# A change to a kernel

A Trainium2 kernel in raw Bass. Each change is traced through the code before it is run; then its result is given, and at the end why.

## The inputs

From the reference program:

~~~python
D_MODEL = 1024
BATCH = 1
SEQ = 256
DEPTH = 2
N_MIXERS = 2
N_RWKV = (DEPTH + N_MIXERS - 1) // N_MIXERS
N_NSA = DEPTH // N_MIXERS
N_VRES = N_RWKV - 1
NORM_EPS = 1e-6
MLP_HIDDEN = 4 * D_MODEL
RWKV_HEAD_DIM = 64
RWKV_HEADS = D_MODEL // RWKV_HEAD_DIM
RWKV_GN_EPS = 64e-5
LORA_DECAY = max(32, int(round(1.8 * D_MODEL ** 0.5 / 32)) * 32)
LORA_ICLR = max(32, int(round(1.8 * D_MODEL ** 0.5 / 32)) * 32)
LORA_VRES = max(32, int(round(1.3 * D_MODEL ** 0.5 / 32)) * 32)
LORA_GATE = max(32, int(round(0.6 * D_MODEL ** 0.8 / 32)) * 32)
NSA_HEAD_DIM = 64
NSA_HEADS = D_MODEL // NSA_HEAD_DIM
NSA_KV_HEADS = NSA_HEADS // 4
NSA_GROUP = NSA_HEADS // NSA_KV_HEADS
CMP_BLOCK = 32
CMP_STRIDE = 16
CMP_HIDDEN = 2 * NSA_HEAD_DIM
SLC_BLOCK = 64
N_SELECT = 16
WINDOW = 512
Q_BLOCK = 64
SEL_BIG = 1e9
NSA_Q_COLS = NSA_HEADS * NSA_HEAD_DIM
NSA_KV_COLS = NSA_KV_HEADS * NSA_HEAD_DIM
NSA_IN_COLS = NSA_Q_COLS + 6 * NSA_KV_COLS + 3 * NSA_HEADS
~~~

The reference program's inputs, by name, type and shape:

~~~text
x: float32 [1, 256, 1024]
mix_norm: float32 [2, 1024]
mlp_norm: float32 [2, 1024]
mlp_w1: float32 [2, 1024, 4096]
mlp_w2: float32 [2, 4096, 1024]
rwkv_mu: float32 [1, 6, 1024]
rwkv_w_in: float32 [1, 1024, 3072]
rwkv_w0: float32 [1, 1024]
rwkv_w1: float32 [1, 1024, 64]
rwkv_w2: float32 [1, 64, 1024]
rwkv_a0: float32 [1, 1024]
rwkv_a1: float32 [1, 1024, 64]
rwkv_a2: float32 [1, 64, 1024]
rwkv_v0: float32 [0, 1024]
rwkv_v1: float32 [0, 1024, 32]
rwkv_v2: float32 [0, 32, 1024]
rwkv_g1: float32 [1, 1024, 160]
rwkv_g2: float32 [1, 160, 1024]
rwkv_k_k: float32 [1, 1024]
rwkv_k_a: float32 [1, 1024]
rwkv_r_k: float32 [1, 16, 64]
rwkv_ln_w: float32 [1, 1024]
rwkv_ln_b: float32 [1, 1024]
rwkv_w_out: float32 [1, 1024, 1024]
nsa_w_in: float32 [1, 1024, 2608]
nsa_cmp_pe: float32 [1, 2, 32, 64]
nsa_cmp_w1: float32 [1, 2, 2048, 128]
nsa_cmp_w2: float32 [1, 2, 128, 64]
nsa_q_norm: float32 [1, 64]
nsa_k_norm: float32 [1, 3, 64]
nsa_w_out: float32 [1, 1024, 1024]
~~~

## The kernel

This version passes the check below. Parts that the changes do not touch are left out, as marked.

~~~python
import math
from contextlib import ExitStack
import concourse.bass as bass
import numpy as np
from concourse import mybir
P = 128
D = 1024
T = 256
FT = D // P
TT = T // P
HID = 4 * D
HT = HID // P
HD = 64
H = D // HD
C = 64
# ... lines 16 to 19 left out
GRP = H // HKV
# ... lines 21 to 23 left out
NG = 3 * H
# ... lines 25 to 29 left out
SLOPES = [2.0 ** (-8.0 * (h + 1) / H) for h in range(H)]
# ... lines 31 to 33 left out
def constants():
# ... lines 35 to 37 left out
    same = (s // SUB) == (t // SUB)
    same32 = (s // (2 * SUB)) == (t // (2 * SUB))
    tt = np.arange(C)[None, :]
    cols = {
# ... lines 42 to 50 left out
        "hsel": np.arange(3 * H - 2)[None, :] == (H - 2 + i // HD)[:, None],
        "chunk": np.broadcast_to(np.arange(T)[None, :] % C != 0, (P, T)),
# ... lines 53 to 59 left out
    adc = np.empty((P, TT, H, 16))
    for q in range(TT):
        d = (q * P + i)[:, None] - end[None, :]
        d = np.where((d >= 0) & (np.arange(16) < NB)[None, :], d, FAR)
        for h in range(H):
# ... lines 65 to 69 left out
    at, off = {}, 0
    for n, v in cols.items():
        at[n] = (off, v.shape[1])
# ... lines 73 to 77 left out
for _n, _w in (("ident", P), ("mean", P), ("pair", P), ("center", P), ("gmask", 2 * C), ("lmask16", C), ("lmask32", C),
               ("lmask64", C), ("eye64", C), ("hsel", 3 * H - 2), ("chunk", T),
               ("dist", P * TT * (TT + 1) // 2), ("adc", TT * H * 16), ("unit", P), ("shift", P), ("last", 2)):
# ... lines 81 to 83 left out
def rwkv_nsa_trunk(nc, t, out):
# ... lines 85 to 91 left out
    def place(name, shape, off=None, dt=f32):
        size = 4 * int(np.prod(shape[1:]))
        if off is None:
            off = base[0]
            base[0] = (off + size + 63) // 64 * 64
        return nc.alloc_sbuf_tensor_at(name, shape, dt, offset=off)
# ... lines 98 to 102 left out
    cst = place("cst", [P, kept])
    par = place("par", [P, 144])
    tiny = place("tiny", [P, 8])
# ... lines 106 to 108 left out
    BLK = 4 * FT * T
    blk = base[0]
    off = lambda n, b=0: blk + n * BLK + b
    misc = blk + 16 * BLK
# ... lines 113 to 131 left out
    hg0 = place("hg0", [P, T], misc + 128)
    hg1 = place("hg1", [P, T], misc + 128 + 4 * T)
# ... lines 134 to 143 left out
    kkr = place("kkr", [P, 2, C], misc + 4224)
    AR = place("AR", [P, FT, NCH, 2, C], off(7))
    BK = place("BK", [P, FT, NCH, 2, C], off(9))
    UV = place("UV", [P, NCH, D], off(4))
    BKT = place("BKT", [P, NCH, D], off(0))
    Gs = [place(f"Gs{n}", [P, FT, NCH, 2 * C], off([14, 12][n])) for n in range(2)]
    NP_ = 8
    NPAIR = FT * NCH // NP_ // 2
    DP = [place(f"DP{n}", [P, NP_, 2, C], off(12 + n)) for n in range(2)]
    LT = [place(f"LT{n}", [P, NP_, C], off(12 + n, 4096)) for n in range(2)]
    E32 = [place(f"E32{n}", [P, NP_, C], off(14 + n)) for n in range(2)]
    E64 = [place(f"E64{n}", [P, NP_, C], off(14 + n, 4096)) for n in range(2)]
    INV = {"L": 1, "sq1": 2, "sq2": 3, "add2": 4, "sq3": 5, "add3": 6, "add4": 7, "m32a": 8, "m32b": 9,
           "m64a": 10, "m64b": 11}
    NINV, NDVE, NACT, NPOOL = 11, 13, 5, 2
    Lr = [place(f"Lr{n}", [P, NP_, C], off(6, 2048 * n)) for n in range(2)]
    Rinv = place("Rinv", [P, FT * NCH, C], off(3))
    PC = place("PC", [P, FT, NCH], misc)
    rst = place("rst", [H, 2 * C], off(1, 6144))
    XS = [place(f"XS{n}", [P, FT // 2, 2, C], misc + 128 + 2048 * n) for n in range(2)]
    STt = [place(f"STt{n}", [P, FT // 2, C], roots + 1024 * n) for n in range(2)]
    ST = [[place(f"ST{n}{b}", [P, FT // 2, C], misc + 4224 + 2048 * n + 1024 * b) for b in range(2)] for n in range(2)]
    spread = place("spread", [P, D], misc + 8320)
    YQ = place("YQ", [P, FT, C], off(6))
    YC = place("YC", [P, FT, C], off(6, 2048))
    YF = [place(f"YF{n}", [P, FT, C], off(6, 4096 + 2048 * n)) for n in range(2)]
    yh = place("yh", [P, FT, T], off(9), r32)
    yl = place("yl", [P, FT, T], off(10), r32)
    hh = place("hh", [P, HT, T], off(0), r32)
    hl = place("hl", [P, HT, T], off(4), r32)
    rl = place("rl", [P, 2, 2, T], off(8))
    s2 = place("s2", [P, 2, 2, T], off(8, 4096))
    sqn = place("sqn", [P, FT, T], off(8))
    cw1 = place("cw1", [P, 2, CB // 2, P], off(9))
    cw2 = place("cw2", [P, 2, 2, HD], off(14))
    gw = place("gw", [P, FT, NG], off(14, 1024))
    perow = place("perow", [2 * CB, 2, HD], off(14, 2560))
    pec = place("pec", [P, 2 * CB], off(14, 3072))
    Qn = place("Qn", [P, FT, T], off(1))
    kv = place("kv", [P, 4, 2, T], off(2))
    vt = place("vt", [P, 2, TT, NKV], off(3))
    gat = place("gat", [P, TT, NG], off(3, 4096))
    kcm = place("kcm", [P, HKV, 2, 16], off(7, 6144))
    hid = place("hid", [P, HKV * 16], off(3, 4864))
    gu = place("gu", [P, 2, HKV * 16], off(3, 5376))
    hpad = place("hpad", [P, HKV, 4, 32], off(3, 5888))
    kd = place("kd", [P, 2, HKV, T], off(4))
    Zc = place("Zc", [P, 2, CB // 2, HKV * 16], off(5))
    ksq = place("ksq", [P, 2, 2, T], off(6))
    ht = place("ht", [P, P], off(6, 4096))
# ... lines 194 to 200 stand in the diff
    rqT = place("rqT", [H, T], misc + 5248)
    vblk = place("vblk", [P, HKV, 4 * HD], off(7))
    Sc = place("Sc", [P, TT, H, 32], off(8))
    PcT = place("PcT", [P, TT, HKV, P], off(8, 4096))
    csm = place("csm", [P, 4, TT, H], off(7, 4096))
    SB = [place(f"SB{n}", [P, 4, T], o) for n, o in enumerate([off(0), off(0, 4096), off(11), off(11, 4096)])]
    PT = place("PT", [P, 2, 4, TT, P], off(5))
    qss = place("qss", [P, FT, T], off(0))
    nmx = place("nmx", [P, 4, 4], off(7, 5120))
    den = place("den", [P, TT, 2, H], off(7, 5376))
    cof = place("cof", [P, TT, 2, H], off(7, 5888))
    otok = place("otok", [P, TT, D], off(9))
    ps = ctx.enter_context(nc.psum_tensor("ps", [P, 8, 512], f32))
    def cc(name, p0=0, p1=P):
        o, w = CONST_AT[name]
        return cst[p0:p1, o:o + w]
    names = ["mix0", "mix1", "mlp0", "mlp1", "mu0", "mu1", "mu2", "mu3", "mu4", "mu5", "w0", "a0",
             "k_k", "k_a", "r_k", "ln_w", "ln_b"]
    pcol = {n: FT * i for i, n in enumerate(names)}
    for i, n in enumerate(["qn", "kn0", "kn1", "kn2"]):
        pcol[n] = FT * len(names) + i
    NPAR = FT * len(names) + 4
    def pv(name, k=0):
        return par[:, pcol[name] + k:pcol[name] + k + 1]
    def kview(w):
        return w.rearrange("(k p) n -> p k n", p=P)
    w_in, w_o = kview(t["rwkv_w_in"][0]), kview(t["rwkv_w_out"][0])
    n_in, n_o = kview(t["nsa_w_in"][0]), kview(t["nsa_w_out"][0])
    m1 = [kview(t["mlp_w1"][i]) for i in range(2)]
    m2 = [kview(t["mlp_w2"][i]) for i in range(2)]
    UNITS = [("r", 8), ("k", 8), ("v", 8), ("o0", 8), ("a1", 32), ("a2", 32), ("kc", 4), ("ks", 4), ("q", 8), ("vv", 4),
             ("o1", 8), ("b1", 32), ("b2", 32)]
    U0, n = {}, 0
    for name, cnt in UNITS:
        U0[name] = n
        n += cnt
    NU = n
    GROUPS = [("r", 4, "act"), ("k", 4, "act"), ("v", 4, "act"),
              ("o0", 4, "dve"), ("a1", 16, "dve"), ("a2", 4, "dve"), ("kc", 2, "dve"), ("ks", 2, "dve"), ("q", 4, "dve"),
              ("vv", 2, "act"), ("o1", 4, "dve"), ("b1", 16, "dve"), ("b2", 4, "dve")]
    G0, EV0, n, ev = {}, {}, 0, {"act": 0, "dve": 0}
    for name, cnt, who in GROUPS:
        G0[name], EV0[name] = n, ev[who]
        n += cnt
        ev[who] += cnt
    XH0 = {x: 4 * i for i, x in enumerate(["r", "k", "v", "a", "nsa", "b"])}
    XL0 = {"r": ("xl_dve", 0, 4), "k": ("xl_dve", 4, 4), "v": ("xl_dve", 8, 4), "a": ("xl_dve", 12, 8),
# ... lines 248 to 254 stand in the diff
            sems[name] = ctx.enter_context(nc.semaphore(name))
        return sems[name]
    with ctx:
        raw_in = [sem(f"raw_in{s}") for s in range(RING)]
        hi_ready = sem("hi_ready")
        lo_ready = sem("lo_ready")
        unit_used = sem("unit_used")
        ev_act = sem("ev_act")
        ev_dve = sem("ev_dve")
        block = ctx.enter_context(nc.Block())
        @block.sync
        def _(sp):
            sp.dma_start(tokc[:, :], t["consts"][:, kept:]).then_inc(sem("tok_in"), 16)
            sp.dma_start(xtok[:, 0, :], t["x"][0, 0:P, :]).then_inc(sem("x_in0"), 16)
            sp.dma_start(xtok[:, 1, :], t["x"][0, P:T, :]).then_inc(sem("x_in1"), 16)
            sp.dma_start(par[:, 0:NPAR], t["par"]).then_inc(sem("par_in"), 16)
            def load(u, src):
                s = u % RING if isinstance(u, int) else None
                dst = raw[:, s, :].rearrange("p (k n) -> p k n", n=GW)
                if u >= RING:
                    sp.wait_ge(lo_ready, u - RING + 1)
                sp.dma_start(dst, src).then_inc(raw_in[s], 16)
            def pairs(name, view, col0, lo, hi):
                for j in range(lo, hi):
                    c0 = col0 + (j // 2) * GW
                    load(U0[name] + j, view[:, 4 * (j % 2):4 * (j % 2) + 4, c0:c0 + GW])
            lo = sem("lora_in")
            pairs("r", w_in, 0, 0, 4)
            sp.dma_start(cst[:, :], t["consts"][:, 0:kept]).then_inc(sem("cst_rest"), 16)
            sp.dma_start(ldown[:, :, 0:LD], kview(t["rwkv_w1"][0])).then_inc(lo, 16)
            sp.dma_start(ldown[:, :, LD:LD + LI], kview(t["rwkv_a1"][0])).then_inc(lo, 16)
            sp.dma_start(ldown[:, :, LD + LI:lw], kview(t["rwkv_g1"][0])).then_inc(lo, 16)
            sp.dma_start(lup[0:LD, :], t["rwkv_w2"][0]).then_inc(lo, 16)
            sp.dma_start(lup[LD:LD + LI, :], t["rwkv_a2"][0]).then_inc(lo, 16)
            sp.dma_start(lup_g0[:, :], t["rwkv_g2"][0][0:P, :]).then_inc(lo, 16)
            sp.wait_ge(sem("g_zero"), 2)
            sp.dma_start(lup_g1[0:LG - P, :], t["rwkv_g2"][0][P:LG, :]).then_inc(lo, 16)
            pairs("r", w_in, 0, 4, 8)
            sp.dma_start(spread[:, :], t["spread"]).then_inc(sem("spread_in"), 16)
            pairs("k", w_in, D, 0, 8)
            pairs("v", w_in, 2 * D, 0, 8)
            pairs("o0", w_o, 0, 0, 4)
            sp.dma_start(h[:, :, :], kview(t["xT"])).then_inc(sem("h_in"), 16)
            pairs("o0", w_o, 0, 4, 8)
            def compress_piece(n):
                cs = sem("cmp_in")
                if n == 0:
                    sp.wait_ge(ev_dve, EV0["o0"] + 4)
# ... lines 303 to 328 left out
            pairs("kc", n_in, NQ, 0, 4)
# ... lines 330 to 339 left out
        def _(pe):
# ... lines 341 to 384 left out
            for k in range(FT):
                feats = slice(k * P, (k + 1) * P)
# ... lines 387 to 390 left out
            def mean_pe(i):
                pe.wait_ge(sem("sq_sum"), i)
                for k in range(2):
                    last = mm(ps[:, 4, 0:T], cc("mean"), sqn[:, k, :], start=(k == 0), stop=(k == 1))
                if i == 2:
                    for q in range(TT):
                        for k in range(2):
                            last = mm(ps[:, 4, T + q:T + q + 1], sqn[:, k, q * P:(q + 1) * P], cc("mean")[:, 0:1],
                                      start=(k == 0), stop=(k == 1))
                last.then_inc(sem("ms_ready"), 1)
            def hsel(k):
                return cc("hsel")[:, H - 2 - 2 * k:2 * H - 2 - 2 * k]
            def hspread(k):
                return spread[0:H, k * P:(k + 1) * P]
            def quarter_sums(bank, x, tiles):
                for k in tiles:
                    w = cc("hsel")[:, H - 2 - 2 * k:3 * H - 2 - 2 * k]
                    for i in range(4):
                        last = mm(ps[32 * i:32 * i + 32, bank, 0:C], w, x(k)[:, C * i:C * i + C],
                                  start=(k == tiles[0]), stop=(k == tiles[-1]))
                return last
# ... lines 412 to 427 left out
            def wa_up(k):
# ... lines 429 to 431 left out
                for i in range(2):
                    half = slice(LD * i, LD * i + LD)
# ... lines 434 to 465 left out
            quarter_sums(6, lambda k: sq2[:, k, :], range(FT)).then_inc(sem("kk_pe"), 1)
            def between_v(g):
# ... lines 468 to 474 left out
                if g == 2:
                    pe.wait_ge(sem("rk"), 1)
                    pe.wait_ge(sem("kkn_used"), 1)
                    for j in range(4):
                        last = mm(ps[:, 4 + j, :], cc("pair"), t11[:, 2 * j:2 * j + 2, :], start=True, stop=True)
                    last.then_inc(sem("kk_pe"), 1)
            def b_k(c):
                b = 4 + 2 * (c % 2)
                for k in range(FT):
                    last = nc.tensor.transpose(ps[:, b + k // 4, (k % 4) * P:(k % 4 + 1) * P],
                                               BK[:, k, c, :, :], cc("ident"))
# ... lines 486 to 494 left out
            for q in range(TT):
                for k in range(FT):
                    last = nc.tensor.transpose(ps[:, 2 * q + k // 4, (k % 4) * P:(k % 4 + 1) * P],
                                               V[:, k, q * P:(q + 1) * P], cc("ident"))
# ... lines 499 to 502 left out
            def at(e):
                return slice(HD * e, HD * e + HD)
# ... lines 505 to 532 left out
            def idle_products(bank, count):
                for n in range(count):
                    mm(ps[:, bank, 0:T], cc("ident"), cc("chunk"), start=True, stop=True)
# ... lines 536 to 592 left out
            def hk(half):
                for k_ in range(FT // 2):
                    for e in range(2):
                        k = half * FT // 2 + k_
                        yield k_, k, e, 2 * k_ + e, slice((2 * k + e) * HD, (2 * k + e + 1) * HD)
            def gn_mean(c):
# ... lines 599 to 602 left out
                mm(ps[:, 6, :], cc("center"), AR[:, :, c, 1, :], start=True, stop=True).then_inc(sem("mean_pe"), 1)
            def gn_var(c):
                pe.wait_ge(sem("y_sq"), c + 1)
                for k in range(FT):
                    last = mm(ps[0:H, 7, 0:C], hsel(k), YQ[:, k, :], start=(k == 0), stop=(k == FT - 1))
# ... lines 608 to 671 left out
            def keep_warm(count):
                for n in range(count):
                    mm(ps[:, 4, 0:T], cc("ident"), cc("chunk"), start=True, stop=True)
# ... lines 675 to 710 left out
            linear8("kc", xh[0], xl[0], "nsa", between_kc, groups=2)
            def between_ks(g):
                if g == 0:
# ... lines 714 to 717 left out
                    nc.tensor.transpose(ps[:, 5, 0:2 * CB], perow[:, :, :], cst[0:2 * CB, 0:2 * CB])\
                        .then_inc(sem("nsa_pe"), 1)
                if g == 1:
                    pe.wait_ge(sem("gates_r"), 1)
                    pe.wait_ge(sem("pe_col"), 1)
                    for q in range(TT):
                        last = nc.tensor.transpose(ps[:, 5, q * 64:q * 64 + NG], gcol[:, q * P:(q + 1) * P], cst[0:NG, 0:NG])
                    last.then_inc(sem("rows_T"), 1)
            linear8("ks", xh[0], xl[0], between=between_ks, groups=2)
            def between_q(g):
                if g == 0:
                    pe.wait_ge(sem("ksq_r"), 1)
                    quarter_sums(7, lambda k: ksq[:, k // 2, k % 2, :], range(4)).then_inc(sem("nsa_pe"), 1)
                    pe.wait_ge(sem("zc"), 1)
                    pe.wait_ge(sem("zeroed"), 3)
# ... lines 733 to 737 left out
                    last.then_inc(sem("nsa_pe"), 1)
                if g == 1:
# ... lines 740 to 742 left out
                    quarter_spread((4, 5, 6, 7), qkr[:, 3, :], range(4)).then_inc(sem("nsa_pe"), 1)
                if g == 2:
                    pe.wait_ge(sem("kd_ready"), 4)
                    pe.wait_ge(sem("hid_rows"), 1)
                    nc.tensor.transpose(ps[:, 7, 0:P], ht[:, :], cc("ident")).then_inc(sem("rows_T"), 1)
                if g == 3:
# ... lines 749 to 753 left out
                    last.then_inc(sem("nsa_pe"), 1)
            linear8("q", xh[0], xl[0], between=between_q)
            def values(j):
# ... lines 757 to 759 left out
                for k in range(4):
                    kk_ = 4 * (j % 2) + k
                    for q in range(TT):
                        o = ps[:, bank, q * GW:(q + 1) * GW]
                        tq = slice(q * P, (q + 1) * P)
# ... lines 765 to 771 left out
            def scores(n):
                j, q, b = items[n]
                if n >= 2:
                    pe.wait_ge(sem("s_read"), n - 1)
                if n < 2:
                    pe.wait_ge(sem("kd_copied"), 4)
                w = (q + 1) * P
                for i in range(2):
                    for e in range(2):
                        k = 2 * j + i
                        qe = slice(HD * e, HD * e + HD)
                        last = mm(ps[:, 2 * (n % 2) + e, i * T:i * T + w], Qn[qe, k, q * P:(q + 1) * P],
                                  kd[qe, b, j, 0:w], start=True, stop=True)
                last.then_inc(sem("s_pe2"), 1)
            def transposes(n):
                j, q, b = items[n]
                pe.wait_ge(sem("p_scaled"), n + 1)
                if n >= 1:
                    pe.wait_ge(sem("pt_read"), n)
                for s in range(q + 1):
                    for i in range(4):
                        last = nc.tensor.transpose(ps[:, 4 + s, i * P:(i + 1) * P],
                                                   SB[n % 4][:, i, s * P:(s + 1) * P], cc("ident"))
                last.then_inc(sem("t_pe"), 1)
            def weighted(n):
                j, q, b = items[n]
                g = n // 2
                bank = 6 + g % 2
                if b == 0 and g >= 2:
                    pe.wait_ge(sem("att_lower"), g - 1)
                if b == 0 and g == 1:
                    pe.wait_ge(sem("pct_r"), 2)
                pe.wait_ge(sem("pt_read"), n + 1)
                for s in range(q + 1):
                    for e in range(2):
                        half = slice(HD * e, HD * e + HD)
                        last = mm(ps[half, bank, 0:2 * P], vt[:, b, s, j * HD:(j + 1) * HD],
                                  PT[:, n % 2, :, s, :].rearrange("p (m a) t -> p m a t", a=2)[:, :, e, :],
                                  start=(b == 0 and s == 0), stop=False, skip_group_check=True)
                if b == 1:
                    if g == 0:
                        pe.wait_ge(sem("pct_r"), 1)
                    for m in range(2):
                        last = mm(ps[:, bank, m * P:(m + 1) * P], vblk[:, j, m * P:(m + 1) * P], PcT[:, q, j, :],
                                  start=False, stop=True, skip_group_check=True)
                last.then_inc(sem("pv_pe"), 1)
            def compressed_T(q):
                for j in range(HKV):
                    last = nc.tensor.transpose(ps[:, 7, j * P:(j + 1) * P], Sc[:, q, 4 * j:4 * j + 4, :], cc("ident"))
                last.then_inc(sem("nsa_pe"), 1)
            values(0)
# ... lines 823 to 834 stand in the diff
            last.then_inc(sem("nsa_pe"), 1)
            values(1)
            def spread_q(j):
                pe.wait_ge(sem("rqT_ready"), 1)
                if j == 3:
                    pe.wait_ge(sem("q_scaled"), 1)
                for k in range(2):
                    last = mm(ps[:, 7 - 3 * (j == 2), k * T:(k + 1) * T], hspread(2 * j + k), rqT[:, :], start=True, stop=True)
                last.then_inc(sem("q_spread"), 1)
            spread_q(1)
            scores(1)
            scores(2)
            spread_q(2)
            spread_q(3)
            pe.wait_ge(sem("kcm_r"), 2)
            pe.wait_ge(sem("vblk_r"), 4)
            pe.wait_ge(sem("q_scaled"), 3)
            for q in range(TT):
                for k in range(FT):
                    o = q * T + k * 32
                    last = mm(ps[:, 5, o:o + 32], Qn[:, k, q * P:(q + 1) * P], kcm[:, k // 2, :, :],
                              start=True, stop=True)
            last.then_inc(sem("nsa_pe"), 1)
            scores(3)
            values(2)
            transposes(0)
            values(3)
            for n in range(1, len(items)):
                if n + 3 < len(items):
                    scores(n + 3)
                if n == 2:
                    pe.wait_ge(sem("csub"), 1)
                if n == len(items) - 2:
                    pe.wait_ge(sem("s_read"), len(items) - 1)
                    pe.wait_ge(lo_ready, U0["o1"] + 1)
                    unit_mm(U0["o1"] % RING, 0, 0, FT, xh[1], xl[1], "o1").then_inc(unit_used, 1)
                transposes(n)
                if n == 1:
                    pe.wait_ge(ev_act, EV0["vv"] + 1)
                weighted(n - 1)
                if n == 1:
                    pe.wait_ge(ev_act, EV0["vv"] + 2)
                if n == 1 or n == 2:
                    pe.wait_ge(sem("pc_ready"), 1)
                    compressed_T(n - 1)
            weighted(len(items) - 1)
            linear8("o1", xh[1], xl[1], "o1", done=1)
            mlp_pe("b1", "b2", xh[0], xl[0], "b", 3)
            for q in range(TT):
                for k in range(FT):
                    if q == 0 and k % 2 == 0:
                        pe.wait_ge(ev_dve, EV0["b2"] + k // 2 + 1)
                    last = nc.tensor.transpose(ps[:, 4 + 2 * q + k // 4, (k % 4) * P:(k % 4 + 1) * P],
                                               h[:, k, q * P:(q + 1) * P], cc("ident"))
                last.then_inc(sem("fin_pe"), 1)
        @block.scalar
        def _(act):
# ... lines 892 to 894 left out
            def step(ins):
                cnt[0] += 1
                ins.then_inc(aown, 1)
            def settle():
                act.wait_ge(aown, cnt[0])
# ... lines 900 to 917 left out
            step(A(tiny[:, 2:3], tiny[:, 0:1], ACT.Sqrt))
            for q in range(TT):
                act.wait_ge(sem(f"x_in{q}"), 16)
                step(A(sqs[:, :], xtok[:, q, :], ACT.Square, accum_out=tiny[:, 4 + q:5 + q]))
                settle()
            A(tiny[:, 4:6], tiny[:, 4:6], ACT.Sqrt, bias=tiny[:, 0:1], scale=1.0 / D).then_inc(sem("tok_root"), 1)
# ... lines 924 to 931 left out
            def root(i):
                w = T + TT if i == 2 else T
                act.wait_ge(sem("ms_ready"), i)
                A(rs[:, 0:w], ps[:, 4, 0:w], ACT.Sqrt, bias=tiny[:, 0:1]).then_inc(sem("rs_ready"), 1)
            def table():
                step(A(tiny[:, 2:3], tiny[:, 0:1], ACT.Sqrt))
# ... lines 938 to 967 left out
            def sigmoids(k):
                act.wait_ge(sem("up_pe"), k + 1)
                b = 4 + 2 * (k % 2)
                A(Sg[:, k, :], ps[:, b, 0:T], ACT.Sigmoid, bias=pv("w0", k)).then_inc(sem("up_out"), 1)
                A(Ai[:, k, :], ps[:, b + 1, 0:T], ACT.Sigmoid, bias=pv("a0", k)).then_inc(sem("up_out"), 1)
# ... lines 973 to 1001 left out
            settle()
# ... lines 1003 to 1005 left out
            A(kkr[:, 0, :], ps[:, 6, 0:C], ACT.Sqrt).then_inc(sem("kk_root"), 1)
# ... lines 1007 to 1059 left out
            def gn_sqrt(c):
                act.wait_ge(sem("var_pe"), c + 1)
                A(rst[:, C:2 * C], ps[0:H, 7, 0:C], ACT.Sqrt, bias=tiny[0:H, 1:2], scale=1.0 / HD).then_inc(sem("y_std"), 1)
# ... lines 1063 to 1122 left out
                        if g == 2:
                            table()
                        gain_upper(*after, n2, g)
            residual_act("o0", 1, "mlp0")
            mlp_act("a1", "a2", 1, 0, (2, "mix1"))
            def aheads(name, g):
                ahead(U0[name] + 2 * g)
                ahead(U0[name] + 2 * g + 1)
            ahead(U0["kc"])
            root(2)
            ahead(U0["kc"] + 1)
            aheads("kc", 1)
            aheads("ks", 0)
            act.wait_ge(sem("gates_in"), 1)
            A(gcol[:, :], gcol[:, :], ACT.Sigmoid).then_inc(sem("gates_r"), 1)
            act.wait_ge(ev_dve, EV0["ks"] + 2)
            A(ksq[:, :, :, :], kv[:, 2:4, :, :], ACT.Square).then_inc(sem("ksq_r"), 1)
            aheads("ks", 1)
            act.wait_ge(sem("rows_T"), 1)
            A(gat[:, :, :], ps[:, 5, 0:128].rearrange("p (q n) -> p q n", q=TT)[:, :, 0:NG], ACT.Copy)\
                .then_inc(sem("gates_r"), 1)
            aheads("q", 0)
            act.wait_ge(sem("nsa_pe"), NSA_PE["k_sum"])
            A(qkr[:, 2, :], ps[:, 7, 0:C], ACT.Sqrt, bias=tiny[:, 0:1], scale=1.0 / HD).then_inc(sem("k_root"), 1)
            act.wait_ge(sem("gelu_in"), 1)
            A(gt[:, :], gt[:, :], ACT.Sigmoid, scale=GELU_A).then_inc(sem("gelu_sig"), 1)
            def square_q(half):
                part = slice(4 * half, 4 * half + 4)
                act.wait_ge(ev_dve, EV0["q"] + 2 * half + 2)
                A(qss[:, part, :], Qn[:, part, :], ACT.Square).then_inc(sem("qsq"), 1)
            aheads("q", 1)
            square_q(0)
            for b in range(2):
                for e in range(2):
                    act.wait_ge(sem("kd_ready"), 2 * b + e + 1)
                    own, other = (slice(HD * x, HD * x + HD) for x in (e, 1 - e))
                    view = kd[:, b, :, :].rearrange("p (m a) t -> p m a t", a=2)
                    A(view[other, :, e, :], view[own, :, e, :], ACT.Copy).then_inc(sem("kd_copied"), 1)
            aheads("q", 2)
            aheads("q", 3)
            act.wait_ge(sem("nsa_pe"), NSA_PE["cmp2"])
            act.wait_ge(sem("hid_k"), 1)
            A(gu[:, 0, :], ps[:, 5, 0:HKV * 16], ACT.Square).then_inc(sem("kcsq"), 1)
            square_q(1)
            act.wait_ge(sem("zeroed"), 5)
            for a in range(4):
                o = vblk[32 * a:32 * a + 32, :, a * HD:(a + 1) * HD]
                i_ = ps[32 * a:32 * a + 32, 5, 128:128 + HKV * HD].rearrange("p (j n) -> p j n", n=HD)
                A(o, i_, ACT.Copy).then_inc(sem("vblk_r"), 1)
# ... lines 1172 to 1179 stand in the diff
            def values(b):
                act.wait_ge(unit_used, U0["vv"] + 2 * b + 2)
                act.wait_ge(sem("ri_ready"), 2)
                step(A(vt[:, b, 0, :], ps[:, 6 + b, 0:GW], ACT.Copy, scale=ri[:, T:T + 1]))
                settle()
                A(vt[:, b, 1, :], ps[:, 6 + b, GW:2 * GW], ACT.Copy, scale=ri[:, T + 1:T + 2]).then_inc(ev_act, 1)
            def compressed_copy(q):
                act.wait_ge(sem("nsa_pe"), NSA_PE[f"pct{q}"])
                A(PcT[:, q, :, :].rearrange("p j n -> p (j n)"), ps[:, 7, :], ACT.Copy).then_inc(sem("pct_r"), 1)
            items = [(j, q, b) for j in range(HKV) for q in range(TT) for b in range(2)]
            def exps(n):
                j, q, b = items[n]
                w = (q + 1) * P
                act.wait_ge(sem("mx_ready"), n + 1)
                for i in range(4):
                    hd = 4 * j + i
                    o = A(SB[n % 4][:, i, 0:w], SB[n % 4][:, i, 0:w], ACT.Exp, bias=nmx[:, n % 4, i:i + 1], scale=nrq[:, q, hd:hd + 1] if j == 0 else -1.0,
                          accum_out=den[:, q, b, hd:hd + 1])
                    step(o)
                settle()
                act.sem_inc(sem("p_ready"), 1)
            def pt_copy(n):
                j, q, b = items[n]
                act.wait_ge(sem("t_pe"), n + 1)
                if n >= 2:
                    act.wait_ge(sem("pv_pe"), n - 1)
                A(PT[:, n % 2, :, 0:q + 1, :].rearrange("p i s t -> p s i t"),
                  ps[:, 4:5 + q, :].rearrange("p s (i t) -> p s i t", t=P), ACT.Copy).then_inc(sem("pt_read"), 1)
            def out_upper(g):
                j, q = g // 2, g % 2
                act.wait_ge(sem("pv_pe"), 2 * g + 2)
                A(xh[1][:, 2 * j:2 * j + 2, q * P:(q + 1) * P], ps[:, 6 + g % 2, 0:2 * P].rearrange("p (m t) -> p m t", t=P),
                  ACT.Copy).then_inc(sem("att_upper"), 1)
            for n in range(len(items) + 2):
                if n < len(items):
                    exps(n)
                if n == 0:
                    values(0)
                if n == 1:
                    ahead(U0["vv"])
                if n == 3:
                    values(1)
                if n == 2:
                    act.wait_ge(sem("csub"), 1)
                    A(Sc[:, :, :, 0:16], Sc[:, :, :, 0:16], ACT.Exp).then_inc(sem("cexp"), 1)
                if n >= 2:
                    pt_copy(n - 2)
                if n == 3 or n == 4:
                    compressed_copy(n - 3)
# ... lines 1229 to 1241 left out
        def _(dve):
# ... lines 1243 to 1245 left out
            def step(ins):
                cnt[0] += 1
                ins.then_inc(down, 1)
            def settle():
                dve.wait_ge(down, cnt[0])
# ... lines 1251 to 1257 left out
            v.memset(tiny[:, 0:1], EPS).then_inc(sem("eps_set"), 1)
            v.memset(tiny[:, 1:2], GN_EPS).then_inc(sem("eps_set"), 1)
            v.memset(tiny[:, 3:4], HD * EPS).then_inc(sem("eps_set"), 1)
            dve.wait_ge(sem("tok_root"), 1)
            step(v.reciprocal(tiny[:, 6:8], tiny[:, 4:6]))
            settle()
            dve.wait_ge(sem("tok_in"), 16)
            for q in range(TT):
                v.tensor_scalar(tokmat[:, q, :], tokc[:, 0:2 * P], tiny[:, 6 + q:7 + q], None, ALU.mult).then_inc(sem("tok_ready"), 1)
            v.tensor_scalar(lastcol[:, :], tokc[:, 2 * P:2 * P + 2], tiny[:, 6:7], None, ALU.mult).then_inc(sem("tok_ready"), 1)
            dve.wait_ge(sem("par_in"), 16)
            def mix_pair(mu, dst, n):
# ... lines 1270 to 1272 left out
                settle()
                dve.sem_inc(sem("mix_ready"), 1)
            def lower(x, b, n):
                part = slice(2 * n, 2 * n + 2)
# ... lines 1277 to 1287 left out
            def add_square(i, m):
                dve.wait_ge(sem("sq_ready"), 4 * (i - 1) + m + 1)
                step(v.tensor_tensor(sqn[:, 0:2, :], sqn[:, 0:2, :], sqn[:, 2 * m:2 * m + 2, :], ALU.add))
                settle()
# ... lines 1292 to 1298 left out
            def normal(count):
                return ri[:, 0:T].unsqueeze(1).broadcast_to([P, count, T])
# ... lines 1301 to 1345 left out
            def wide(name):
                return par[:, pcol[name]:pcol[name] + FT].unsqueeze(2).broadcast_to([P, FT, T])
# ... lines 1348 to 1351 left out
            for k in range(FT):
                step(v.tensor_tensor_scan(CSm[:, k, :], cc("chunk"), Sg[:, k, :], 0.0, ALU.mult, ALU.add))
            settle()
# ... lines 1355 to 1359 left out
            settle()
# ... lines 1361 to 1364 left out
            settle()
            step(v.scalar_tensor_tensor(K[:, :, :], t11[:, :, :], 1.0, K[:, :, :], ALU.add, ALU.mult))
            settle()
# ... lines 1368 to 1370 left out
            settle()
# ... lines 1372 to 1380 left out
            settle()
# ... lines 1382 to 1395 left out
            settle()
# ... lines 1397 to 1403 left out
            def mask_g(half):
                for n in range(8):
# ... lines 1406 to 1409 left out
                    v.tensor_tensor(Gs[half][:, n, :, :], ps[:, n, :].rearrange("p (c n) -> p c n", c=NCH),
                                    cc("gmask").unsqueeze(1).broadcast_to([P, NCH, 2 * C]), ALU.mult)\
# ... lines 1412 to 1416 left out
            for pair in range(NPAIR):
# ... lines 1418 to 1425 left out
                for s in range(2):
                    done, power, prod = sem(f"inv_dve{s}"), DP[s][:, :, 0, :], DP[s][:, :, 1, :]
                    after_act(s, 1)
                    v.tensor_tensor(LT[s][:, :, :], Lr[s][:, :, :], cc("lmask16").unsqueeze(1).broadcast_to([P, NP_, C]),
# ... lines 1430 to 1433 left out
                    v.tensor_tensor(prod, power, cc("eye64").unsqueeze(1).broadcast_to([P, NP_, C]), ALU.add).then_inc(done, 1)
# ... lines 1435 to 1470 left out
            for c in range(NCH):
# ... lines 1472 to 1481 left out
                if c < NCH - 1:
                    for half in range(2):
                        dve.wait_ge(sem(f"s_pe{half}"), c + 1)
                        s_in = ps[:, 3 * half, 0:GW].rearrange("p (k n) -> p k n", n=C)
                        pc = PC[:, half * 4:half * 4 + 4, c:c + 1].broadcast_to([P, FT // 2, C])
                        if c:
                            step(v.tensor_tensor(STt[half][:, :, :], s_in, ST[half][(c - 1) % 2][:, :, :], ALU.add))
                            settle()
# ... lines 1490 to 1497 left out
            def late(c):
                return YF[c % 2][:, :, :], slice(c * C, (c + 1) * C)
# ... lines 1500 to 1581 left out
            settle()
            dve.sem_inc(sem("xn_ready"), 1)
            ahead(U0["kc"])
            inverse_root(2)
            scaled("kc", 0, kv[:, 0, :, :])
            step(v.tensor_scalar(tiny[:, 4:7], par[:, pcol["kn0"]:pcol["kn0"] + 3], pv("qn"), None, ALU.mult))
            ahead(U0["kc"] + 1)
            ahead2("kc", 2)
            scaled("kc", 1, kv[:, 1, :, :])
            settle()
            ahead2("ks", 0)
            scaled("ks", 0, kv[:, 2, :, :])
            dve.wait_ge(sem("nsa_pe"), NSA_PE["gate"])
# ... lines 1595 to 1597 left out
            dve.wait_ge(ev_dve, EV0["kc"] + 2)
            for b in range(2):
                for j in range(HKV):
                    e, m = j % 2, j // 2
                    for half in range(2):
                        src = kv[HD * e:HD * e + HD, b, m, CS * half:CS * half + CS * NB].rearrange("p (n l) -> p l n", l=CS)
                        emb = pec[HD * e:HD * e + HD, b * CB + CS * half:b * CB + CS * half + CS].unsqueeze(2)\
                            .broadcast_to([HD, CS, NB])
                        step(v.tensor_tensor(Zc[HD * half:HD * half + HD, b, :, j * 16:j * 16 + NB], src, emb, ALU.add))
                if b == 0:
                    scaled("ks", 1, kv[:, 3, :, :])
            settle()
            dve.sem_inc(sem("zc"), 1)
            ahead2("ks", 2)
            scaled("q", 0, Qn[:, 0:2, :])
            ahead2("q", 0)
            dve.wait_ge(sem("k_root"), 1)
            v.reciprocal(qkr[:, 3, :], qkr[:, 2, :]).then_inc(sem("k_inv"), 1)
            dve.wait_ge(sem("nsa_pe"), NSA_PE["cmp"])
            step(v.tensor_copy(ht[:, :], ps[:, 4, 0:P]))
            settle()
            step(v.tensor_tensor(gt[:, :], ht[:, :], ht[:, :], ALU.mult))
            settle()
            step(v.tensor_scalar(gt[:, :], gt[:, :], GELU_B, 1.0, ALU.mult, ALU.add))
            settle()
            v.tensor_tensor(gt[:, :], gt[:, :], ht[:, :], ALU.mult).then_inc(sem("gelu_in"), 1)
            dve.wait_ge(sem("gelu_sig"), 1)
            v.tensor_tensor(ht[:, :], ht[:, :], gt[:, :], ALU.mult).then_inc(sem("hid_rows"), 1)
            scaled("q", 1, Qn[:, 2:4, :])
            ahead2("q", 2)
            dve.wait_ge(sem("nsa_pe"), NSA_PE["k_spread"])
            for b in range(2):
                for e in range(2):
                    src = slice(HD * e, HD * e + HD)
                    g = tiny[src, 5 + b:6 + b]
                    for m in range(2):
                        turned = ps[src, 4:8, P * b + C * m:P * b + C * m + C]
                        ins = v.scalar_tensor_tensor(kd[src, b, 2 * m + e, :].rearrange("p (i n) -> p i n", n=C),
                                                     kv[src, 2 + b, m, :].rearrange("p (i n) -> p i n", n=C), g, turned,
                                                     ALU.mult, ALU.mult)
                    ins.then_inc(sem("kd_ready"), 1)
            dve.wait_ge(sem("rows_T"), 2)
            dve.wait_ge(sem("zeroed"), 6)
            step(v.tensor_copy(hid[:, :], ps[:, 7, 0:HKV * 16]))
            step(v.tensor_copy(hpad[:, :, :, 0:NB], ps[:, 7, 64:64 + HKV * 16].rearrange("p (j n) -> p j n", n=16)[:, :, 0:NB]
                               .unsqueeze(2).broadcast_to([P, HKV, 4, NB])))
            settle()
            dve.sem_inc(sem("hid_k"), 1)
            scaled("q", 2, Qn[:, 4:6, :])
            ahead2("q", 4)
            scaled("q", 3, Qn[:, 6:8, :])
            ahead2("q", 6)
            dve.wait_ge(sem("kcrs"), 1)
            step(v.reciprocal(gu[:, 1, :], gu[:, 1, :]))
            settle()
            dve.wait_ge(sem("zeroed"), 7)
            for e in range(2):
                q = slice(HD * e, HD * e + HD)
# ... lines 1656 to 1668 stand in the diff
                dve.wait_ge(sem("q_spread"), j)
                v.tensor_tensor(x, x, ps[:, 7 - 3 * (j == 2), :].rearrange("p (k n) -> p k n", n=T), ALU.mult)\
                    .then_inc(sem("q_scaled"), 1)
            gv = gat[:, :, :].rearrange("p q (h b) -> p q h b", b=3)
            adc = cc("adc").rearrange("p (q h n) -> p q h n", q=TT, n=16)
            cb = lambda n: csm[:, n, :, :].unsqueeze(3).broadcast_to([P, TT, H, NB])
            def compressed_scores():
                dve.wait_ge(sem("nsa_pe"), NSA_PE["sc"])
                raw_ = ps[:, 5, :].rearrange("p (q h n) -> p q h n", q=TT, n=16)
                step(v.tensor_tensor(Sc[:, :, 0:4, 0:NB], raw_[:, :, 0:4, 0:NB],
                                     nrq[:, :, 0:4].unsqueeze(3).broadcast_to([P, TT, 4, NB]), ALU.mult))
                step(v.tensor_tensor(Sc[:, :, 4:H, 0:NB], raw_[:, :, 4:H, 0:NB], adc[:, :, 4:H, 0:NB], ALU.add))
                settle()
                step(v.tensor_tensor(Sc[:, :, 0:4, 0:NB], adc[:, :, 0:4, 0:NB], Sc[:, :, 0:4, 0:NB], ALU.subtract))
                settle()
                step(v.tensor_reduce(csm[:, 0, :, :], Sc[:, :, :, 0:NB], AXX, ALU.max))
                settle()
                step(v.tensor_scalar(csm[:, 0, :, :], csm[:, 0, :, :], FLOOR, None, ALU.max))
                settle()
                v.tensor_tensor(Sc[:, :, :, 0:NB], Sc[:, :, :, 0:NB], cb(0), ALU.subtract).then_inc(sem("csub"), 1)
            def compressed_gates():
                dve.wait_ge(sem("cexp"), 1)
                step(v.tensor_reduce(csm[:, 1, :, :], Sc[:, :, :, 0:NB], AXX, ALU.add))
                settle()
                step(v.tensor_scalar(csm[:, 1, :, :], csm[:, 1, :, :], 1e-30, None, ALU.max))
                settle()
                step(v.reciprocal(csm[:, 2, :, :], csm[:, 1, :, :]))
                settle()
                dve.wait_ge(sem("gates_r"), 2)
                step(v.tensor_tensor(csm[:, 3, :, :], csm[:, 2, :, :], gv[:, :, :, 0], ALU.mult))
                settle()
                step(v.tensor_tensor(Sc[:, :, :, 0:NB], Sc[:, :, :, 0:NB], cb(3), ALU.mult))
                step(v.memset(Sc[:, :, :, NB:16], 0.0))
                settle()
                dve.sem_inc(sem("pc_ready"), 1)
            items = [(j, q, b) for j in range(HKV) for q in range(TT) for b in range(2)]
            dist = cc("dist")
            def soft(n):
                j, q, b = items[n]
                w = (q + 1) * P
                d = dist[:, 0:P] if q == 0 else dist[:, P:P + T]
                dve.wait_ge(sem("s_pe2"), n + 1)
                if n >= 4:
                    dve.wait_ge(sem("t_pe"), n - 3)
                for i in range(4):
                    step(v.scalar_tensor_tensor(SB[n % 4][:, i, 0:w], d, qsl[:, q, i:i + 1] if j == 0 else SLOPES[4 * j + i],
                                                ps[:, 2 * (n % 2) + i % 2, (i // 2) * T:(i // 2) * T + w], ALU.mult, ALU.subtract))
                settle()
                dve.sem_inc(sem("s_read"), 1)
# ... lines 1718 to 1721 left out
                settle()
                v.scalar_tensor_tensor(nmx[:, n % 4, :], nmx[:, n % 4, :], -1.0, nrq[:, q, 4 * j:4 * j + 4], ALU.mult, ALU.mult)\
                    .then_inc(sem("mx_ready"), 1)
            def coefficient(n):
                j, q, b = items[n]
                hs = slice(4 * j, 4 * j + 4)
# ... lines 1728 to 1730 left out
                settle()
                v.tensor_tensor(c_, c_, gv[:, q, hs, 1 + b], ALU.mult).then_inc(sem("cof_ready"), 1)
            def out_lower(g):
                j, q = g // 2, g % 2
                part = (slice(None), slice(2 * j, 2 * j + 2), slice(q * P, (q + 1) * P))
# ... lines 1736 to 1764 left out
        def _(pool):
# ... lines 1766 to 1774 left out
            for pair in range(NPAIR):
                for s in range(2):
# ... lines 1777 to 1779 left out
                    for dst, name in ((E32[s], "lmask32"), (E64[s], "lmask64")):
                        g.tensor_tensor(dst[:, :, :], Lr[s][:, :, :], cc(name).unsqueeze(1).broadcast_to([P, NP_, C]), ALU.mult)\
# ... lines 1782 to 1785 left out
            for half in range(2):
                g.memset(XS[half][:, :, :, :], 0.0).then_inc(sem("zeroed"), 1)
            pool.wait_ge(sem("zeroed"), 2)
            g.memset(UV[0:HD, :, :], 0.0).then_inc(sem("u_zero"), 1)
            def wide(name):
                return par[:, pcol[name]:pcol[name] + FT].unsqueeze(2).broadcast_to([P, FT, T])
# ... lines 1792 to 1798 left out
            for c in range(NCH - 2):
                pool.wait_ge(sem("y_scaled"), c + 1)
                tok = slice(c * C, (c + 1) * C)
# ... lines 1802 to 1807 left out
            pool.wait_ge(sem("nsa_pe"), NSA_PE["gate"])
            last_block = Zc[:, :, :, :].rearrange("p b l (j n) -> p (b l j) n", n=16)[:, :, NB:16]
            for x in (last_block, hpad[:, :, :, :], vblk[:, :, :], Sc[:, :, :, :], kcm[:, :, :, :]):
                g.memset(x, 0.0).then_inc(sem("zeroed"), 1)
            for n in range(4):
                g.memset(slp[:, n:n + 1], SLOPES[n]).then_inc(sem("zeroed"), 1)
            for n, (q, b) in enumerate([(q, b) for _ in range(HKV) for q in range(TT) for b in range(2)]):
# ... lines 1815 to 1818 left out
                g.tensor_tensor(x, x, cof[:, q, b, 4 * j:4 * j + 4].unsqueeze(2).broadcast_to([P, 4, w]), ALU.mult)\
# ... lines 1820 to 1839 left out
    consts, at = constants()
# ... lines 1841 to 1851 left out
~~~

## The check

Each version is built for the chip and then run in the instruction-level simulator with its race detector on. The run must end, and the outputs must be finite and agree with the reference within bounds. A version can fail by a data race, a semaphore race, a deadlock, NaN or inf, wrong values, a read of memory that it has not written, or a refusal by the build. The simulator fills memory that was never written with NaN and refuses most reads of bytes that still belong to an earlier tile.

## Change 1, to the kernel above

~~~diff
--- before.py
+++ after.py
@@ -194,7 +194,7 @@
     gcol = place("gcol", [NG, T], off(6, 6144))
     gt = place("gt", [P, P], off(6, 5120))
     qkr = place("qkr", [P, 4, C], misc + 4224)
-    nq = place("nq", [P, TT, H], misc + 4224)
+    qrt = place("qrt", [P, C], misc + 6272)
     nrq = place("nrq", [P, TT, H], misc + 4224 + 128)
     qsl = place("qsl", [P, TT, 4], misc + 4224 + 256)
     slp = place("slp", [P, 4], misc + 4224 + 384)
@@ -248,7 +248,7 @@
            "nsa": ("xl_dve", 20, 8), "b": ("xl_dve", 28, 8)}
     MIX0 = {x: 4 * i for i, x in enumerate(["r", "k", "w", "a", "v", "g"])}
     KK_PE = {"kk_sum": 1, "kk_spread": 2, "rk_sum": 3}
-    NSA_PE = {"gate": 1, "k_sum": 2, "cmp": 3, "k_spread": 4, "cmp2": 5, "kc": 6, "q_sum": 7, "rq_T": 8, "sc": 9, "pct0": 10, "pct1": 11}
+    NSA_PE = {"gate": 1, "k_sum": 2, "cmp": 3, "k_spread": 4, "cmp2": 5, "kc": 6, "q_sum": 7, "q_turn": 8, "rq_T": 9, "sc": 10, "pct0": 11, "pct1": 12}
     sems = {}
     def sem(name):
         if name not in sems:
@@ -823,12 +823,14 @@
             pe.wait_ge(sem("kcsq"), 1)
             mm(ps[:, 4, 0:HKV * 16], cc("pair"), gu[:, 0, :], start=True, stop=True).then_inc(sem("nsa_pe"), 1)
             pe.wait_ge(sem("qsq"), 2)
-            for q in range(TT):
-                for k in range(FT):
-                    last = mm(ps[:, 3, q * H + 2 * k:q * H + 2 * k + 2], qss[:, k, q * P:(q + 1) * P],
-                              cc("hsel")[:, H - 2:H], start=True, stop=True)
+            quarter_sums(3, lambda k: qss[:, k, :], range(FT)).then_inc(sem("nsa_pe"), 1)
+            scores(0)
+            pe.wait_ge(sem("q_root"), 1)
+            for i in range(4):
+                r = slice(32 * i, 32 * i + 32)
+                last = mm(ps[64 * (i % 2):64 * (i % 2) + 64, 2, (i // 2) * 32:(i // 2) * 32 + 32], qrt[r, :],
+                          cst[r, 32 * i:32 * i + 32], start=True, stop=True)
             last.then_inc(sem("nsa_pe"), 1)
-            scores(0)
             pe.wait_ge(sem("nrq_ready"), 1)
             for q in range(TT):
                 last = nc.tensor.transpose(ps[0:H, 4, q * P:(q + 1) * P], nrq[:, q, :], cc("ident"))
@@ -1172,8 +1174,7 @@
             act.wait_ge(sem("nsa_pe"), NSA_PE["kc"])
             A(gu[:, 1, :], ps[:, 4, 0:HKV * 16], ACT.Sqrt, bias=tiny[:, 0:1], scale=1.0 / HD).then_inc(sem("kcrs"), 1)
             act.wait_ge(sem("nsa_pe"), NSA_PE["q_sum"])
-            A(nq[:, :, :], ps[:, 3, 0:TT * H].rearrange("p (q h) -> p q h", h=H), ACT.Sqrt, bias=tiny[:, 3:4])\
-                .then_inc(sem("q_root"), 1)
+            A(qrt[:, :], ps[:, 3, 0:C], ACT.Sqrt, bias=tiny[:, 3:4]).then_inc(sem("q_root"), 1)
             step(A(tiny[:, 2:3], tiny[:, 0:1], ACT.Exp))
             act.wait_ge(sem("nsa_pe"), NSA_PE["rq_T"])
             A(rqT[:, :], ps[0:H, 4, 0:T], ACT.Copy, scale=-1.0).then_inc(sem("rqT_ready"), 1)
@@ -1656,13 +1657,13 @@
                 view = lambda x: x.rearrange("p (j n) -> p j n", n=16)[:, :, 0:NB]
                 v.scalar_tensor_tensor(kcm[q, :, e, 0:NB], view(ps[q, 5, 0:HKV * 16]), tiny[q, 4:5],
                                        view(gu[q, 1, :]), ALU.mult, ALU.mult).then_inc(sem("kcm_r"), 1)
-            dve.wait_ge(sem("q_root"), 1)
-            step(v.tensor_scalar(nrq[:, :, :], nq[:, :, :], -1.0, None, ALU.mult))
+            dve.wait_ge(sem("nsa_pe"), NSA_PE["q_turn"])
+            dve.wait_ge(sem("zeroed"), 7 + 4)
+            nq = ps[:, 2, 0:64].rearrange("p (q h) -> p q h", h=32)
+            step(v.tensor_scalar(nrq[:, :, :], nq[:, :, 0:H], -1.0, None, ALU.mult))
+            step(v.tensor_tensor(qsl[:, :, :], nq[:, :, 0:4], slp[:, :].unsqueeze(1).broadcast_to([P, TT, 4]), ALU.mult))
             settle()
             v.reciprocal(nrq[:, :, :], nrq[:, :, :]).then_inc(sem("nrq_ready"), 1)
-            dve.wait_ge(sem("zeroed"), 7 + 4)
-            step(v.tensor_tensor(qsl[:, :, :], nq[:, :, 0:4], slp[:, :].unsqueeze(1).broadcast_to([P, TT, 4]), ALU.mult))
-            settle()
             dve.wait_ge(sem("nrq_ready"), 1)
             def scale_q(j):
                 x = Qn[:, 2 * j:2 * j + 2, :]
~~~

### Trace

1. The diff, hunk by hunk.
- Hunk 1: `nq` is removed. `qrt` [P, 64] fp32 is placed at `misc + 6272`.
- Hunk 2: `NSA_PE` gains `"q_turn": 8`, and later values rise by one.
- Hunk 3 (PE): the `q_sum` matmuls become `quarter_sums(3, ...)`. After `scores(0)` come a wait on `q_root` and four matmuls from `qrt` into bank 2, with one new `nsa_pe` increment.
- Hunk 4 (ACT): the Sqrt reads `ps[:, 3, 0:C]` and writes `qrt`.
- Hunk 5 (DVE): it waits on `q_turn` and `zeroed` 11, then reads `nq` from `ps[:, 2, 0:64]` for `nrq` and `qsl`.

2. The `nsa_pe` count. In PE order the increments are `kc` 6, `quarter_sums` 7, the four new matmuls 8, the `nrq` transposes 9, the `kcm` product 10, and `compressed_T` 11 and 12. This matches the new table, and the printed waits look the values up by name.

3. Placement of `qrt`. It takes 256 bytes, from misc+6272 to misc+6528. `rqT` spans misc+5248 to 5248+1024 = 6272, so the two touch without overlapping. `ST[1][0]` at misc+4224+2048 = 6272 belongs to the RWKV phase. ACT reaches the Sqrt only after waits on `nsa_pe`, which follow that layer's output. ACT writes all of `qrt` before `q_root`, and PE reads it only after `pe.wait_ge(sem("q_root"), 1)`.

4. Values of the new path. `quarter_sums` uses `hsel[:, 14-2k:46-2k]`, which is 32 columns wide. The one for partition p sits at column 14 + p//64, so at window position 2k + p//64, the head number.
- Output partition 32i + h, column c, holds the sum for head h and token 64i + c. Rows 16 to 31 of each quadrant sum to 0, and the Sqrt with bias `HD * EPS` keeps them finite.
- For the turn, the stationary operand `qrt[r, :]` is [32, 64] and the moving operand is a [32, 32] diagonal block of `cst`. The printed transposes use `cst[0:NG, 0:NG]` as an identity, which places `ident` at offset 0.
- i=0 writes partitions 0-63, columns 0-31 (tokens 0-63). i=1 writes partitions 64-127, columns 0-31. i=2 writes partitions 0-63, columns 32-63 (tokens 128-191). i=3 writes partitions 64-127, columns 32-63.
- Read as `(q h)` with h=32, this is token q·128 + p and head h, the old layout of `nq`.
- i=2 starts a group in the quadrants i=0 used. That clears bits and leaves data, and nothing accumulates afterwards. The arithmetic agrees with the old code.

5. Bank 3 in `quarter_sums`. All four i share the full 128 contraction rows and write four different quadrants, each with `start=(k == tiles[0])`. These are column tiles, each with its own zero region. ACT reads after `q_sum`. The next PE write to bank 3 is `scores(1)` (banks 2 and 3), which stands after `pe.wait_ge(sem("q_root"), 1)`. That wait closes the reuse.

6. Can the new waits form a cycle? PE waits on `q_root`, which ACT gives after `q_sum`, already incremented by PE. DVE waits on `q_turn` and then gives `nrq_ready`, which PE awaits next. `scores(0)` needs `kd_copied` 4, which ACT gives earlier in its stream. `zeroed` 11 is 2 + 5 + 4 memsets on Pool, with two further counts implied by the waits at 3, 5, 6 and 7: those index `last_block` 3, `hpad` 4, `vblk` 5, `Sc` 6, `kcm` 7, then four `slp` to 11. So the total is exactly 11 with nothing extra, and it depends only on `gate`. No cycle forms.

7. Bank 2, later writer. `scores(1)` writes `ps[:, 2 + e, ...]` with w = 128, covering columns 0-63 of bank 2. It stands after `pe.wait_ge(sem("nrq_ready"), 1)`. DVE increments that on the reciprocal, after the `settle()` that covers both reads of `nq`. The overwrite is ordered.

8. Bank 2, earlier readers. The last earlier use would be a `linear8("q", ...)` group evacuated by `scaled("q", g, ...)`. The bank choice is in lines left out. PE has passed `qsq` 2, which follows `ev_dve` at `EV0["q"] + 4`, so all four evacuations have completed whichever banks they used. `scores(0)` uses banks 0 and 1, and `values(0)` is read from bank 6.

9. Operands. `tensor_scalar` reads one PSUM input. `tensor_tensor` reads `nq` from PSUM and `slp` from SBUF, which is one PSUM tensor input, the most allowed. Both write fp32 to SBUF. The row starts 0, 32, 64, 96 and the output starts 0 and 64 match the tile positions in the Trainium skill, "TensorE: Matmul & The Clock Gate". `nrq` and `qsl` overlie `qkr[:, 0:2]`, and the later DVE wait only delays those writes.

10. Neighbours of the four new matmuls on PE. Each contracts over 32 partitions starting at 32i, so each sits in a different row tile, and all four write bank 2 back to back with no wait between them.
- i=0 (rows 0-31) and i=2 (rows 64-95) both write quadrants 0 and 1.
- i=1 (rows 32-63) and i=3 (rows 96-127) both write quadrants 2 and 3.
- Does queue order protect them? The TensorE page says matmuls start and end in program order, but that row tiles run concurrently, starting a few nanoseconds apart.
- The Trainium skill, "PSUM — Partial Sum Buffer", says different row tiles cannot access one bank at the same time and software must synchronise them. It reports a collision measured for two row tiles of one tiling mode on one bank and quadrant, at four or more fp32 columns. These write 32 columns each.
- Disjoint columns do not help, since the unit of collision is bank and quadrant.
- The printed `scores` sends its two row halves to different banks through `2 * (n % 2) + e`, and `weighted` splits by column tile only. The new loop has no such separation, and its only increment is on `last`.
- The body of `quarter_spread((4, 5, 6, 7), ...)` is left out.
- No line orders i=0 against i=2, or i=1 against i=3.

11. Weighing. Counts, placement, layout, cross-engine order and operand legality all close. One fault stays open: writes from four row tiles into bank 2 with nothing between them, two pairs sharing quadrants. It lies in the instruction stream itself, so it is present on every schedule, and it is met just after `q_root` first fires. The values would be right if the writes were serial, so wrong numbers rank below it. A refusal at build for these tile shapes is possible, but the cited rules allow them. The forecast is a PSUM bank conflict on bank 2, reported as a data race.

Verdict before the run: it fails with a data race (chance of passing: 17 in 100).

### Result

The version failed with a data race.

~~~text
PsumBankConflict: PSUM bank conflict (core 0): PE WRITE(ps) and the earlier PE WRITE(ps) both use PSUM bank 2, partitions 0-31, and nothing orders them: the earlier instruction is PE instruction #4210 and engine PE is only synchronized with PE instructions through #4205. PSUM collision: two Tensor Engine matmuls from different row tiles (stationary operands at SBUF partitions 0 and 64, tiling mode 32x64) write the same PSUM bank quadrant (partitions 0-63 and 0-63) without ordering. The PE array runs different row tiles of one tiling mode concurrently; on trn2 this is NRT error 1004 (PSUM_COLLISION) at 4 or more fp32 columns per matmul and silently wrong sums at 1-2 columns.
Prior Instruction I-4270 :  PE Matmult wait:S[q_root]>=1 out=[dt.float32@ps_set+1024:[[4096, 64], [1, 32]]] in=[dt.float32@cst_53_set:[[2094, 32], [1, 32]], dt.float32@qrt_152_set:[[64, 32], [1, 64]]] start_tensor_calc=True stop_tensor_calc=True tile_size=(32, 64) tile_position=(0, 0) 
Current Instruction I-4272 :  PE Matmult out=[dt.float32@ps_set+1056:[[4096, 64], [1, 32]]] in=[dt.float32@cst_53_set+134080:[[2094, 32], [1, 32]], dt.float32@qrt_152_set+4096:[[64, 32], [1, 64]]] start_tensor_calc=True stop_tensor_calc=True tile_size=(32, 64) tile_position=(64, 0) 
~~~

## Trying a fix

Step 10 found it: I-4270 (i=0, row tile 0) and I-4272 (i=2, row tile 64) write bank 2, partitions 0-63, unordered. The same slip joins i=1 and i=3. Giving each token half its own bank, 2 or 3, supplies the separation without a wait.

~~~diff
--- before.py
+++ after.py
@@ -829,5 +829,5 @@
             for i in range(4):
                 r = slice(32 * i, 32 * i + 32)
-                last = mm(ps[64 * (i % 2):64 * (i % 2) + 64, 2, (i // 2) * 32:(i // 2) * 32 + 32], qrt[r, :],
+                last = mm(ps[64 * (i % 2):64 * (i % 2) + 64, 2 + i // 2, 0:32], qrt[r, :],
                           cst[r, 32 * i:32 * i + 32], start=True, stop=True)
             last.then_inc(sem("nsa_pe"), 1)
@@ -1660,5 +1660,5 @@
             dve.wait_ge(sem("nsa_pe"), NSA_PE["q_turn"])
             dve.wait_ge(sem("zeroed"), 7 + 4)
-            nq = ps[:, 2, 0:64].rearrange("p (q h) -> p q h", h=32)
+            nq = ps[:, 2:4, 0:32]
             step(v.tensor_scalar(nrq[:, :, :], nq[:, :, 0:H], -1.0, None, ALU.mult))
             step(v.tensor_tensor(qsl[:, :, :], nq[:, :, 0:4], slp[:, :].unsqueeze(1).broadcast_to([P, TT, 4]), ALU.mult))
~~~

Bank 2 now takes i=0 and i=1, bank 3 takes i=2 and i=3, each pair in disjoint quadrants. Bank 3 is free because q_root follows the Sqrt that reads it; scores(1) rewrites both banks only after nrq_ready, behind the settled reads. The view stays [P, 2, 32] and no count changes. The remaining risks are a fault hidden behind the first, such as a left-out user of the bytes of qrt, or numerical bounds; both seem small. Chance of passing: 88 in 100.

The patched version passed the check.

The run confirms that banks 2 and 3 clear the conflict and that bounds and counts hold; the patched version was not run on a chip. The patch cures the fault for i=0 against i=2 and for i=1 against i=3, with no order added. It gives up no part of the change, only holds 32 columns of bank 3 until `nrq_ready`. A wait between trips i=1 and i=2, on a semaphore that the earlier matmuls increment on completion, would be another way to mend it.

## Why change 1 failed

The rule stands in the Trainium skill, "PSUM — Partial Sum Buffer": different row tiles may not write one bank and quadrant at the same time, whatever their columns, and software has to keep them apart. The message adds that the array runs row tiles of one tiling mode concurrently. At four or more columns that page gives error 1004, so a run on a chip would be expected to end with it. Before the change, each `q_sum` matmul contracted over all 128 partitions, so there was one row tile and queue order sufficed.

The trace in hindsight. Step 10 decided it: it named the colliding pairs and cited the right rule.

Step 6 is false at "with two further counts implied": the printed Pool increments are 2 + 5 + 4 = 11, and no further counts exist, as the same step then concludes.

Steps 3 and 8 rested on left-out lines, and step 4 inferred `ident` at offset 0; the patched version keeps the placement and the operands, and it passes. The doubt in step 11 about a build refusal is settled: tile size (32, 64) built. The pair i=1 and i=3 is not reported; the patch separates it too.

In the patched version i=0 and i=1 still share bank 2 on different quadrants, and i=2 and i=3 share bank 3 in the same way. The checker's rule is per quadrant, while the vendor sentence quoted on the PSUM page forbids different row tiles a shared bank outright; that case on a chip is not run.

To carry over. When a change adds back-to-back matmuls whose operands start at different SBUF partitions, list the PSUM bank and quadrants each one writes. Two row tiles of one tiling mode on one bank and quadrant need different banks, different quadrants (as far as the checker's rule goes), a wait for the first one's completion or an explicit drain; disjoint columns do not separate them.
